# Causal masking of the SSD intra-chunk decay moved from the PE accumulation to the VectorE gating step

A Trainium2 kernel in raw Bass, reviewed for correctness before it was run.

## The reference

~~~python
import jax, jax.numpy as jnp
from jax import lax
import numpy as np
D_MODEL = 1024
BATCH = 1
SEQ = 2048
DEPTH = 1
N_META = 16
EXPAND = 2
D_MIX = EXPAND * D_MODEL
POOL_WINDOWS = (2, 4, 8, 16)
N_POOL_GROUPS = len(POOL_WINDOWS)
D_POOL = D_MIX // 4
POOL_GROUP = D_POOL // N_POOL_GROUPS
MAX_WINDOW = max(POOL_WINDOWS)
D_SSM = D_MIX - D_POOL
SSM_HEAD_DIM = 64
N_SSM_HEADS = D_SSM // SSM_HEAD_DIM
N_SSM_GROUPS = 4
HEADS_PER_GROUP = N_SSM_HEADS // N_SSM_GROUPS
D_STATE = 128
CONV_WIDTH = 4
CHUNK = 128
D_XBC = D_SSM + 2 * N_SSM_GROUPS * D_STATE
D_IN_PROJ = D_POOL + D_SSM + D_XBC + N_SSM_HEADS
META_PAD = (-N_META) % CHUNK
D_FF = 4 * D_MODEL
EPS = 1e-5
kernel_name = "hymba_pool_ssd_hybrid"
def rms_norm(x, w):
    x32 = x.astype(jnp.float32)
    y = x32 * lax.rsqrt(jnp.mean(x32 * x32, axis=-1, keepdims=True) + EPS)
    return (y * w.astype(jnp.float32)).astype(x.dtype)
def pool_mixer(u, pool_w, pool_scale):
    bsz, L, _ = u.shape
    ug = u.astype(jnp.float32).reshape(bsz, L, N_POOL_GROUPS, POOL_GROUP)
    csum = jnp.cumsum(ug, axis=1)
    cp = jnp.pad(csum, ((0, 0), (MAX_WINDOW, 0), (0, 0), (0, 0)))
    pos = jnp.arange(L)
    pooled = []
    for gi, w in enumerate(POOL_WINDOWS):
        win_sum = cp[:, MAX_WINDOW:, gi] - cp[:, MAX_WINDOW - w:MAX_WINDOW - w + L, gi]
        count = jnp.minimum(pos + 1, w).astype(jnp.float32)[None, :, None]
        pooled.append(win_sum / count - ug[:, :, gi])
    pooled = jnp.stack(pooled, axis=2)
    mixed = jnp.einsum('blgc,gcd->blgd', pooled, pool_w.astype(jnp.float32))
    out = mixed.reshape(bsz, L, D_POOL) * pool_scale.astype(jnp.float32)
    return out.astype(u.dtype)
def causal_dwconv(x, w, b):
    y = lax.conv_general_dilated(
        x, w[:, None, :].astype(x.dtype), window_strides=(1,),
        padding=[(CONV_WIDTH - 1, 0)], dimension_numbers=('NWC', 'WIO', 'NWC'),
        feature_group_count=x.shape[-1])
    return y + b.astype(x.dtype)
def ssd_chunked(xs, dt, a, bs, cs):
    bsz, T = xs.shape[:2]
    nc = T // CHUNK
    G, R, P, N = N_SSM_GROUPS, HEADS_PER_GROUP, SSM_HEAD_DIM, D_STATE
    x = xs.reshape(bsz, nc, CHUNK, G, R, P)
    d = dt.reshape(bsz, nc, CHUNK, G, R)
    bc = bs.reshape(bsz, nc, CHUNK, G, N)
    cc = cs.reshape(bsz, nc, CHUNK, G, N)
    a_cs = jnp.cumsum(d * a, axis=2)
    xdt = x * d[..., None]
    causal = jnp.tril(jnp.ones((CHUNK, CHUNK), dtype=bool))
    seg = a_cs[:, :, :, None] - a_cs[:, :, None, :]
    decay = jnp.exp(jnp.where(causal[None, None, :, :, None, None], seg, -jnp.inf))
    cb = jnp.einsum('bclgn,bcsgn->bclsg', cc, bc)
    y_diag = jnp.einsum('bclsgr,bcsgrp->bclgrp', cb[..., None] * decay, xdt)
    decay_to_end = jnp.exp(a_cs[:, :, -1:] - a_cs)
    states = jnp.einsum('bclgn,bclgr,bclgrp->bcgrpn', bc, decay_to_end, xdt)
    chunk_decay = jnp.exp(a_cs[:, :, -1])
    def step(carry, inp):
        st, dec = inp
        return carry * dec[..., None, None] + st, carry
    init = jnp.zeros((bsz, G, R, P, N), dtype=xs.dtype)
    _, prev = lax.scan(step, init, (jnp.moveaxis(states, 1, 0), jnp.moveaxis(chunk_decay, 1, 0)))
    prev = jnp.moveaxis(prev, 0, 1)
    y_off = jnp.einsum('bclgn,bcgrpn,bclgr->bclgrp', cc, prev, jnp.exp(a_cs))
    return (y_diag + y_off).reshape(bsz, T, G, R, P)
def ssd_mixer(z, xbc, dt_raw, conv_w, conv_b, dt_bias, a_log, d_skip, ssm_norm_w):
    bsz, L, _ = z.shape
    G, R, P, N = N_SSM_GROUPS, HEADS_PER_GROUP, SSM_HEAD_DIM, D_STATE
    T = L + META_PAD
    xbc_p = jnp.pad(xbc, ((0, 0), (META_PAD, 0), (0, 0)))
    dt_p = jnp.pad(dt_raw, ((0, 0), (META_PAD, 0), (0, 0)))
    xbc_c = jax.nn.silu(causal_dwconv(xbc_p, conv_w, conv_b)).astype(jnp.float32)
    valid = (jnp.arange(T) >= META_PAD)[None, :, None]
    dt = jnp.where(valid, jax.nn.softplus(dt_p.astype(jnp.float32) + dt_bias.astype(jnp.float32)), 0.0)
    xs = xbc_c[..., :D_SSM].reshape(bsz, T, G, R, P)
    bs = xbc_c[..., D_SSM:D_SSM + G * N].reshape(bsz, T, G, N)
    cs = xbc_c[..., D_SSM + G * N:].reshape(bsz, T, G, N)
    a = -jnp.exp(a_log.astype(jnp.float32)).reshape(G, R)
    y = ssd_chunked(xs, dt.reshape(bsz, T, G, R), a, bs, cs)
    y = y + d_skip.astype(jnp.float32).reshape(G, R)[..., None] * xs
    y = y[:, META_PAD:].reshape(bsz, L, G, R * P)
    y = y * jax.nn.silu(z.astype(jnp.float32).reshape(bsz, L, G, R * P))
    y = y * lax.rsqrt(jnp.mean(y * y, axis=-1, keepdims=True) + EPS)
    y = y * ssm_norm_w.astype(jnp.float32).reshape(G, R * P)
    return y.reshape(bsz, L, D_SSM).astype(z.dtype)
def setup_inputs(seed: int = 0) -> dict:
    key = jax.random.key(seed)
    ks = jax.random.split(key, 20)
    f32 = jnp.float32
    nrm = lambda k, shape, s: jax.random.normal(k, shape, f32) * s
    dt0 = jnp.exp(jax.random.uniform(ks[8], (DEPTH, N_SSM_HEADS), f32, np.log(1e-3), np.log(1e-1)))
    return {
        "x": nrm(ks[0], (BATCH, SEQ, D_MODEL), 1.0),
        "meta": nrm(ks[1], (N_META, D_MODEL), 1.0),
        "norm_mix_w": 1.0 + nrm(ks[2], (DEPTH, D_MODEL), 0.05),
        "w_in": nrm(ks[3], (DEPTH, D_MODEL, D_IN_PROJ), D_MODEL ** -0.5),
        "pool_w": nrm(ks[4], (DEPTH, N_POOL_GROUPS, POOL_GROUP, POOL_GROUP), POOL_GROUP ** -0.5),
        "pool_scale": 1.0 + nrm(ks[5], (DEPTH, D_POOL), 0.1),
        "conv_w": nrm(ks[6], (DEPTH, CONV_WIDTH, D_XBC), CONV_WIDTH ** -0.5),
        "conv_b": nrm(ks[7], (DEPTH, D_XBC), 0.02),
        "dt_bias": dt0 + jnp.log(-jnp.expm1(-dt0)),
        "a_log": jnp.log(jax.random.uniform(ks[9], (DEPTH, N_SSM_HEADS), f32, 1.0, 16.0)),
        "d_skip": 1.0 + nrm(ks[10], (DEPTH, N_SSM_HEADS), 0.1),
        "ssm_norm_w": 1.0 + nrm(ks[11], (DEPTH, D_SSM), 0.05),
        "w_out": nrm(ks[12], (DEPTH, D_MIX, D_MODEL), D_MIX ** -0.5),
        "norm_ffn_w": 1.0 + nrm(ks[13], (DEPTH, D_MODEL), 0.05),
        "w_ff1": nrm(ks[14], (DEPTH, D_MODEL, D_FF), D_MODEL ** -0.5),
        "w_ff2": nrm(ks[15], (DEPTH, D_FF, D_MODEL), D_FF ** -0.5),
        "norm_f_w": 1.0 + nrm(ks[16], (D_MODEL,), 0.05),
    }
def reference(x, meta, norm_mix_w, w_in, pool_w, pool_scale, conv_w, conv_b, dt_bias, a_log,
              d_skip, ssm_norm_w, w_out, norm_ffn_w, w_ff1, w_ff2, norm_f_w):
    bsz = x.shape[0]
    h = jnp.concatenate(
        [jnp.broadcast_to(meta[None].astype(x.dtype), (bsz, N_META, D_MODEL)), x], axis=1)
    for i in range(DEPTH):
        hn = rms_norm(h, norm_mix_w[i])
        proj = jnp.einsum('bld,de->ble', hn, w_in[i])
        u = proj[..., :D_POOL]
        z = proj[..., D_POOL:D_POOL + D_SSM]
        xbc = proj[..., D_POOL + D_SSM:D_POOL + D_SSM + D_XBC]
        dt_raw = proj[..., D_POOL + D_SSM + D_XBC:]
        y_pool = pool_mixer(u, pool_w[i], pool_scale[i])
        y_ssm = ssd_mixer(z, xbc, dt_raw, conv_w[i], conv_b[i], dt_bias[i], a_log[i],
                          d_skip[i], ssm_norm_w[i])
        y = jnp.concatenate([y_pool, y_ssm], axis=-1)
        h = h + jnp.einsum('ble,ed->bld', y, w_out[i])
        hn = rms_norm(h, norm_ffn_w[i])
        ff = jnp.square(jax.nn.relu(jnp.einsum('bld,df->blf', hn, w_ff1[i])))
        h = h + jnp.einsum('blf,fd->bld', ff, w_ff2[i])
    out = rms_norm(h, norm_f_w)
    return out[:, N_META:]
_drawn_inputs = setup_inputs
def setup_inputs(seed=0):
    import zlib
    import numpy as np
    out = dict(_drawn_inputs(seed))
    spreads = {}
    factors = {'meta': 2.752, 'conv_b': 2.846}
    for name, (base, spread) in spreads.items():
        noise = np.random.default_rng([zlib.crc32(name.encode()), seed]).standard_normal(out[name].shape)
        drawn = base * np.exp(spread * noise) if base else spread * noise
        out[name] = __import__('jax').numpy.asarray(drawn.astype(out[name].dtype))
    for name, factor in factors.items():
        out[name] = (out[name] * factor).astype(out[name].dtype)
    return out
~~~

## The kernel before

This version passed the check below.

Parts that the change does not touch are left out, as marked.

~~~python
from contextlib import ExitStack
import concourse.bass as bass
from concourse import mybir
P = 128
D_MODEL, SEQ, N_META = 1024, 2048, 16
D_POOL, D_SSM, HEAD = 512, 1536, 64
GROUPS, HEADS_PER_GROUP = 4, 6
HEADS = GROUPS * HEADS_PER_GROUP
GW = HEADS_PER_GROUP * HEAD
D_FF = 4096
EPS = 1e-5
FAR = -1e30
COL_Z, COL_X = D_POOL, D_POOL + D_SSM
COL_B = COL_X + D_SSM
COL_C = COL_B + GROUPS * P
COL_DT = COL_C + GROUPS * P
TB = 512
BLOCKS = SEQ // TB
CH = TB // P
KT = D_MODEL // P
CONV_TILES = (D_SSM + 2 * GROUPS * P) // P
STEPS = GROUPS * CH
UNITS_G = 8
U_POOL = GROUPS * UNITS_G
U_OUT = U_POOL + D_POOL // P
UNITS = U_OUT + 16
RING = 4
UPS = U_OUT
OUT_ORDER = (2, 3, 4, 5, 0, 1, 6, 7)
PAIRS = D_FF // (2 * P)
FIRST = (1, 6, 2, 7, 5, 4, 3)
SECOND = (1, 6, 7, 5, 3, 4, 2)
LEFT = {1: "11", 6: "s2", 2: "12", 7: "s3", 5: "s1", 4: "22", 3: "s4"}
RIGHT = {1: "11", 6: "t2", 2: "21", 7: "t3", 5: "t1", 4: "t4", 3: "22"}
QUARTERS = ("11", "12", "22", "21")
LEFT_SUMS = ("s1", "s2", "s3", "s4")
RIGHT_SUMS = ("t1", "t2", "t3", "t4")
GOES_ON = (6, 7, 3)
INTO = {1: (("11", 1),), 6: (("12", 1),), 7: (("21", 1), ("22", 1)), 5: (("22", 1),),
        3: (("12", 1),), 4: (("21", -1),), 2: (("11", 1),)}
LOW_ON_DVE = (1, 3, 5)
REFILL_ON_POOL = (1, 3, 5)
W_RING = 4
F32 = mybir.dt.float32
F32R = mybir.dt.float32r
ALU = mybir.AluOpType
ACT = mybir.ActivationFunctionType
F_PAR = 5 * TB + 16
F_Z = 2 * F_PAR - 16
F_SIZE = F_Z + 3 * TB
F_NORM_W, F_JUNK = CH * D_MODEL, CH * D_MODEL + 1024
# ... lines 52 to 64 left out
def conv_tile(n):
    g, j = divmod(n, UNITS_G)
    if n >= U_POOL or j >= 5:
        return None
    return [12 + g, 16 + g, 3 * g, 3 * g + 1, 3 * g + 2][j]
def unit_column(n):
# ... lines 71 to 73 left out
    if j >= 5:
        return COL_Z + g * GW + (j - 5) * P
    return COL_X + conv_tile(n) * P
def build(nc, x, meta, norm_mix_w, w_in, pool_w, pool_scale, conv_w, conv_b, dt_bias, a_log,
          d_skip, ssm_norm_w, w_out, norm_ffn_w, w_ff1, w_ff2, norm_f_w, out):
    ctx = ExitStack()
    with ctx:
        def sb(name, shape, dt=F32):
            return ctx.enter_context(nc.sbuf_tensor(name, shape, dt))
        def sem(name):
            return ctx.enter_context(nc.semaphore(name))
# ... lines 85 to 88 left out
        par = sb("par", [P, 132])
        ident = sb("ident", [P, P])
        small = sb("small", [P, 40])
        h_at = nc.sbuf_base
# ... lines 93 to 105 left out
        R0 = nc.sbuf_base
        F = sb("F", [P, F_SIZE])
        pre = sb("pre", [P, 2, TB + 16])
        win_tmp = sb("win_tmp", [P, TB + 16])
        acc = sb("acc", [P, 2, TB + 16])
        E = nc.alloc_sbuf_tensor_at("E", [P, HEADS_PER_GROUP, P], F32, offset=T_lo_at)
        xb = sb("xb", [P, GW + P])
        xdt = sb("xdt", [P, GW])
        xw = sb("xw", [P, GW])
        zs = sb("zs", [P, GW])
        yo = sb("yo", [P, GW])
        ty = sb("ty", [P, GW])
        y = sb("y", [P, GW])
        S = sb("S", [P, GROUPS, GW])
        hist = sb("hist", [P, CONV_TILES, 3])
        phist = sb("phist", [P, 4, 16])
        tri = sb("tri", [P, P])
        ones = sb("ones", [P, P])
        ident_r = sb("ident_r", [P, P], F32R)
        barred = sb("barred", [P, P], F32R)
        pw = sb("pw", [P, 4, P])
        wdt_hi = sb("wdt_hi", [P, KT, HEADS], F32R)
        wdt_lo = sb("wdt_lo", [P, KT, HEADS], F32R)
        acsT = win_tmp[0:56, 0:TB].bitcast(F32R)
        head_of = sb("head_of", [56, 8])
        in_group = sb("in_group", [56, 4])
        not_group = sb("not_group", [56, 4])
        seg_l = sb("seg_l", [120, CH, HEADS_PER_GROUP, P], F32R)
        seg_s = sb("seg_s", [120, 2, TB], F32R)
        NB = CH * HEADS
        dtb = sb("dtb", [P, HEADS])
        dsk = sb("dsk", [P, HEADS])
        expa = sb("expa", [P, HEADS])
        steps_of = E.rearrange("p r l -> p (r l)")
        v, nv, ev, s_, q_, dA, acs, alast = [steps_of[:, i * NB:(i + 1) * NB] for i in range(8)]
        dtt = sb("dtt", [P, NB])
        ea = sb("ea", [P, NB])
        cd = sb("cd", [P, NB])
# ... lines 144 to 172 left out
        h_scr = nc.dram_tensor("h_scr", [SEQ, D_MODEL], F32).ap()
        hT_scr = nc.dram_tensor("hT_scr", [BLOCKS, P, KT, TB], F32).ap()
        hn_scr = nc.dram_tensor("hn_scr", [len(RIGHT_SUMS), P, 4, TB], F32).ap()
        T_scr = nc.dram_tensor("T_scr", [2, 4, 7, P, 4, TB], F32).ap()
        bank = [ctx.enter_context(nc.psum_tensor(f"bank{i}", [P, 512], F32)) for i in range(4)]
        decay_ps = ctx.enter_context(nc.psum_tensor("bank45", [P, 2, 512], F32))
        bank += [decay_ps[:, 0, :], decay_ps[:, 1, :]]
        bank += [ctx.enter_context(nc.psum_tensor(f"bank{i}", [P, 512], F32)) for i in (6, 7)]
        W_CONV, W_BIAS, W_NMIX, W_NFFN, W_PSC, W_NSSM = 0, 80, 100, 108, 116, 120
# ... lines 182 to 186 left out
        def per_head(t, c, g, rows=P):
            o = c * HEADS + g * HEADS_PER_GROUP
            return t[0:rows, o:o + HEADS_PER_GROUP].unsqueeze(2).to_broadcast(
                [rows, HEADS_PER_GROUP, HEAD])
        def by_head(t):
            return t.rearrange("p (r d) -> p r d", d=HEAD)
# ... lines 193 to 236 left out
        xw_ready = sig("xw_ready", STEPS)
        g_ready = sig("g_ready", STEPS)
        yoff_ps = sig("yoff_ps", STEPS)
        yo_ready = sig("yo_ready", STEPS)
# ... lines 241 to 283 left out
        m_feat_ps, m_staged = sem("m_feat_ps"), sem("m_staged")
        p_x, p_sumsq, p_rstd, p_xn = sem("p_x"), sem("p_sumsq"), sem("p_rstd"), sem("p_xn")
        p_ps, p_hi, p_lo = sem("p_ps"), sem("p_hi"), sem("p_lo")
        win = w_in[0]
        pick = acc[0:56, 0, 0:HEADS]
        m_in = F[0:16, 0:1024]
        m_n = F[0:16, 1024:2048]
        m_tok = F[0:16, 0:2048]
        m_hT = F[:, 2048:2176].rearrange("p (k t) -> p k t", t=16)
        TILES = 16
        m_acc = F[:, 2560:2816].rearrange("p (m t) -> p m t", t=16)
        m_pre = F[:, 2880:3184].rearrange("p (m t) -> p m t", t=19)
        m_th = F[:, 3264:3520].rearrange("p (m t) -> p m t", t=16)
        m_tmp = F[:, 3584:3840].rearrange("p (m t) -> p m t", t=16)
        m_feat = bank[2][:, 0:256].rearrange("p (m t) -> p m t", t=16)
        m_rest = bank[3][:, 128:256].rearrange("p (m t) -> p m t", t=16)
        m_xw = F[0:16, 4096:4096 + D_SSM]
        wdt = F[:, 6084:6276].rearrange("p (k c) -> p k c", c=HEADS)
        below = F[:, 5956:6084]
        prow = F[:, 5700:5956].rearrange("p (s c) -> p s c", c=P)
        def m_bank(m):
            return bank[(4, 5, 6, 7, 0, 1)[m // 4]]
        def m_stage(j):
            o = (0, 512, 1024, 1536, 2880, 3392)[j]
            return F[0:16, o:o + 512]
        def softplus_first(dve, src, rows, n, bias):
            steps = dve
            steps.link(nc.vector.tensor_tensor(v[0:rows, 0:n], src, bias, ALU.add))
            return nc.vector.scalar_tensor_tensor(nv[0:rows, 0:n], v[0:rows, 0:n], -1.0,
                                                  v[0:rows, 0:n], ALU.mult, ALU.min)
        def softplus_rest(steps, rows, n, chunks, part=None):
            R, N = slice(0, rows), slice(0, n)
            if part in (0, None):
                steps.link(nc.vector.tensor_scalar(q_[R, N], ev[R, N], 2.0, None, ALU.add))
                steps.link(nc.vector.reciprocal(s_[R, N], q_[R, N]))
                steps.link(nc.vector.tensor_tensor(s_[R, N], s_[R, N], ev[R, N], ALU.mult))
                steps.link(nc.vector.tensor_tensor(q_[R, N], s_[R, N], s_[R, N], ALU.mult))
                steps.link(nc.vector.tensor_scalar(nv[R, N], q_[R, N], 1.0 / 17, None, ALU.mult))
            for k in {0: (15,), 1: (13, 11, 9, 7), 2: (5, 3)}.get(part, (15, 13, 11, 9, 7, 5, 3)):
                steps.link(nc.vector.scalar_tensor_tensor(nv[R, N], nv[R, N], 1.0 / k, q_[R, N],
                                                          ALU.add, ALU.mult))
            if part in (0, 1):
                return None
            steps.link(nc.vector.scalar_tensor_tensor(nv[R, N], nv[R, N], 1.0, s_[R, N],
                                                      ALU.add, ALU.mult))
            steps.link(nc.vector.tensor_scalar(v[R, N], v[R, N], 0.0, None, ALU.max))
            steps.link(nc.vector.scalar_tensor_tensor(dtt[R, N], nv[R, N], 2.0, v[R, N],
                                                      ALU.mult, ALU.add))
            three = "p (c h) -> p c h"
            return nc.vector.scalar_tensor_tensor(
                dA[R, N].rearrange(three, h=HEADS), dtt[R, N].rearrange(three, h=HEADS), -1.0,
                expa[R, :].unsqueeze(1).to_broadcast([rows, chunks, HEADS]), ALU.mult, ALU.mult)
        def put(sp, N, src):
            sp.dma_start(raw[:, N % RING, :].rearrange("p (k c) -> p k c", c=src.shape[2]),
# ... lines 338 to 356 left out
        with nc.Block() as block:
# ... lines 358 to 383 left out
                        sp.dma_start(h[:, :, :], x[0, 0:TB, :].rearrange(
                            "(t p) d -> p t d", p=P)).then_inc(p_x, 16)
                    if m >= RING:
                        sp.wait_ge(meta_used, m - RING + 1)
                    meta_unit(m)
                for n in range(RING):
                    sp.wait_ge(meta_used, 24 - RING + n + 1)
                    put(sp, n, in_unit(n))
            @block.gpsimd
            def _(pool):
                pool.memset(ident[:, :], 0.0).then_inc(c_pool, 1)
                pool.memset(ones[:, :], 1.0).then_inc(c_pool, 1)
                pool.memset(eps[:, :], EPS)
                pool.memset(neg_half[:, :], -0.5).then_inc(c_pool, 1)
                pool.wait_ge(c_pool, 3)
                pool.affine_select(out=ident[:, :], in_=ident[:, :], compare_op=ALU.not_equal,
                                   fill=1.0, base=0, pattern=[[-1, P]], channel_multiplier=1
                                   ).then_inc(c_pool, 1)
                pool.affine_select(out=below[:, :], in_=ones[:, :], compare_op=ALU.is_gt,
                                   fill=0.0, base=0, pattern=[[-1, P]], channel_multiplier=1)
                pool.affine_select(out=tri[:, :], in_=ones[:, :], compare_op=ALU.is_ge,
                                   fill=0.0, base=0, pattern=[[1, P]], channel_multiplier=-1
                                   ).then_inc(c_pool, 1)
                pool.wait_ge(c_act, 1)
                pool.tensor_tensor(rstd[0:16, 0:1], ss[0:16, 0:1], eps[0:16, 0:1], ALU.add
                                   ).then_inc(c_pool, 1)
                pool.wait_ge(c_pool, 6)
                pool.tensor_tensor(rstd[0:16, 1:2], rstd[0:16, 0:1], neg_half[0:16, 0:1],
                                   ALU.pow).then_inc(c_pool, 1)
                pool.wait_ge(p_sumsq, CH)
                pool.tensor_tensor(ssf[:, :], ssf[:, :], eps[:, :], ALU.add).then_inc(p_rstd, 1)
                pool.wait_ge(p_rstd, 1)
                pool.tensor_tensor(r2[:, :], ssf[:, :], neg_half[:, :], ALU.pow
                                   ).then_inc(p_rstd, 1)
                low_part(pool, 0)
                low_part(pool, 1)
            @block.scalar
            def _(act):
# ... lines 422 to 457 left out
            def _(pe):
                pe.wait_ge(c_pool, 5)
                pe.wait_ge(rows_loaded, 16 * 6)
                nc.tensor.transpose(bank[1][:, 0:120], prow[0:120, 0, :], ident[0:120, 0:120])
                nc.tensor.transpose(bank[1][:, 120:132], prow[0:12, 1, :], ident[0:12, 0:12]
                                    ).then_inc(c_pe, 1)
                pe.wait_ge(c_act, 2)
                for k in range(KT):
                    mm = nc.tensor.transpose(bank[2][:, 16 * k:16 * k + 16],
                                             m_n[:, k * P:(k + 1) * P], ident[0:16, 0:16])
                mm.then_inc(c_pe, 1)
                pe.wait_ge(c_vec, 4)
# ... lines 470 to 474 left out
                def to_features(j):
                    pe.wait_ge(m_staged, j + 1)
                    dst = m_feat if j < 4 else m_rest
                    for i in range(4):
                        mm = nc.tensor.transpose(dst[:, (4 * j + i) % TILES, :],
                                                 m_stage(j)[:, i * P:(i + 1) * P],
                                                 ident[0:16, 0:16])
                    return mm
                for m in range(CONV_TILES + 4):
# ... lines 484 to 492 left out
                    if 8 <= m < 16:
# ... lines 494 to 497 left out
                        for t in range(CH):
                            mm = nc.tensor.transpose(bank[2 + k % 2][:, t * P:(t + 1) * P],
                                                     h[:, t, k * P:(k + 1) * P], ident[:, :])
                        mm.then_inc(p_ps, 1)
                    if m == 16:
                        pe.wait_ge(p_lo, KT)
                        pe.wait_ge(c_vec, 6)
                        nc.tensor.matmul(bank[3][0:16, 32:32 + HEADS], tri[0:16, 0:16],
                                         dA[0:16, 0:HEADS], start=True, stop=True)
                        nc.tensor.matmul(bank[3][0:16, 64:64 + HEADS], ones[0:16, 0:16],
                                         dA[0:16, 0:HEADS], start=True, stop=True
                                         ).then_inc(c_pe, 1)
                        for j in range(4):
                            mm = to_features(j)
                        mm.then_inc(m_feat_ps, 1)
                    if m == 20:
                        pe.wait_ge(c_vec, 9)
                        for i in range(TILES):
                            mm = nc.tensor.transpose(
                                bank[4 + i // 4][0:16, (i % 4) * P:(i % 4 + 1) * P],
                                m_acc[:, i, :], ident[:, :])
                        mm.then_inc(c_pe, 1)
                pe.wait_ge(c_vec, 11)
                for g in range(GROUPS):
                    mm = nc.tensor.matmul(bank[4 + g][:, 0:GW],
                                          m_tok[:, D_SSM + g * P:D_SSM + (g + 1) * P],
                                          m_xw[:, g * GW:(g + 1) * GW], start=True, stop=True)
                    mm.then_inc(c_pe, 1)
                to_features(4)
                to_features(5).then_inc(m_feat_ps, 1)
            @block.vector
            def _(dve):
                steps = Steps(dve, sem("m_step"))
                nc.vector.memset(win_tmp[:, :], 0.0).then_inc(c_vec, 1)
                nc.vector.memset(m_pre, 0.0)
                nc.vector.memset(seg_l[:, :, :, :].bitcast(F32), 0.0)
                nc.vector.memset(seg_s[:, :, :].bitcast(F32), 0.0)
                steps.link(nc.vector.memset(pick, 0.0))
                dve.wait_ge(c_pool, 5)
                nc.vector.tensor_copy(ident_r[:, :], ident[:, :])
                nc.vector.tensor_scalar(barred[:, :], below, FAR, None, ALU.mult)
                nc.vector.tensor_copy(pick[0:24, :], ident[0:24, 0:24])
                steps.link(nc.vector.tensor_copy(pick[32:56, :], ident[32:56, 32:56]))
                nc.vector.tensor_reduce(head_of[:, 0:HEADS_PER_GROUP],
                                        pick.rearrange("p (g r) -> p r g", g=GROUPS),
                                        mybir.AxisListType.X, ALU.add)
                steps.link(nc.vector.tensor_reduce(
                    in_group[:, :], pick.rearrange("p (g r) -> p g r", g=GROUPS),
                    mybir.AxisListType.X, ALU.add))
                nc.vector.tensor_scalar(not_group[:, :], in_group[:, :], -1.0, None, ALU.mult)
                per_row = head_of[:, 0:HEADS_PER_GROUP]
                nc.vector.tensor_copy(
                    seg_l[64:120, :, :, :],
                    per_row.unsqueeze(1).unsqueeze(3).to_broadcast([56, CH, HEADS_PER_GROUP, P])
                    ).then_inc(c_vec, 1)
                dve.wait_ge(c_pe, 1)
                nc.vector.tensor_scalar(par[:, 0:100], bank[1][:, 0:100], 0.5, None, ALU.mult)
                nc.vector.tensor_copy(par[:, 100:132], bank[1][:, 100:132]).then_inc(c_vec, 1)
                dve.wait_ge(c_vec, 3)
                dve.wait_ge(c_pe, 2)
                nc.vector.tensor_tensor(
                    m_hT, bank[2][:, 0:128].rearrange("p (k t) -> p k t", t=16),
                    par[:, W_NMIX:W_NMIX + KT].unsqueeze(2).to_broadcast([P, KT, 16]),
                    ALU.mult).then_inc(c_vec, 1)
                dve.wait_ge(c_pe, 3)
# ... lines 563 to 590 left out
                for k in range(4):
                    o = W_CONV + CONV_TILES * k
                    wk = par[:, o:o + TILES].unsqueeze(2).to_broadcast([P, TILES, 16])
                    dst = m_acc if k == 0 else m_tmp
                    steps.link(nc.vector.tensor_tensor(dst, m_pre[:, :, k:k + 16], wk, ALU.mult))
                    if k:
                        steps.link(nc.vector.tensor_tensor(m_acc, m_acc, m_tmp, ALU.add))
                nc.vector.tensor_tensor(
                    m_acc, m_acc, par[:, W_BIAS:W_BIAS + TILES].unsqueeze(2).to_broadcast(
                        [P, TILES, 16]), ALU.add).then_inc(c_vec, 1)
                nc.vector.tensor_copy(hist[:, 0:TILES, :], m_feat[:, :, 13:16])
# ... lines 602 to 614 left out
                nc.vector.tensor_tensor(
                    by_head(m_xw), by_head(m_tok[:, 0:D_SSM]),
                    dtw[0:16, 0:HEADS].unsqueeze(2).to_broadcast([16, HEADS, HEAD]), ALU.mult
                    ).then_inc(c_vec, 1)
                stage(5)
                for g in range(GROUPS):
                    dve.wait_ge(c_pe, 6 + g)
                    nc.vector.tensor_copy(S[:, g, :], bank[4 + g][:, 0:GW])
                dve.wait_ge(m_feat_ps, 2)
                nc.vector.tensor_copy(hist[:, TILES:CONV_TILES, :], m_rest[:, 0:4, 13:16])
# ... lines 625 to 631 left out
        LAST = BLOCKS - 1
        PROD = 7 * PAIRS
        PRODS = 2 * PROD
# ... lines 635 to 681 left out
        RIGHT_HIGH_AT = {(0, 6): 0, (1, 0): 1, (1, 1): 2, (1, 2): 3, (1, 3): 4, (1, 4): 5, (1, 6): 6}
# ... lines 683 to 685 left out
        H_AFTER = ((0, 4), (0, 5), (0, 6), (1, 0))
        def bank1(p, m):
            return bank[4 * (p % 2) + BANK1[m]][:, :]
        QX = 4 * 7
# ... lines 690 to 693 left out
        FINAL = {STEPS2 - 4: 1, STEPS2 - 3: 1, STEPS2 - 2: 0, STEPS2 - 1: 0}
# ... lines 695 to 707 left out
        with nc.Block() as block:
# ... lines 709 to 1055 left out
            def _(act):
                def evac(b, n):
# ... lines 1058 to 1062 left out
                    if ct is not None:
# ... lines 1064 to 1066 left out
                        nc.scalar.activation(acc[:, s, 0:TB], ps, ACT.Identity, scale=w3,
                                             bias=par[:, W_BIAS + ct:W_BIAS + ct + 1])
                        hist_read.wait(act, b, sum(conv_tile(m) is not None for m in range(n + 1)))
                        nc.scalar.activation(hist[:, ct, :], ps[:, TB - 3:TB], ACT.Copy)
                        nc.scalar.activation(pre[:, s, 3:3 + TB], ps, ACT.Copy
# ... lines 1072 to 1159 left out
                for b in range(BLOCKS):
# ... lines 1161 to 1185 left out
                    for q, g, c, n1, n2 in mixer_plan():
# ... lines 1187 to 1197 left out
                        nc.scalar.activation(
                            E[:, :, :].rearrange("p (j r) l -> p j (r l)", j=2),
                            decay_ps[:, :, 0:GW], ACT.Exp).then_inc(exp_ready.sem, 1)
                        if c == 0 and g + 1 < GROUPS:
                            negated_sums(b, g + 1)
# ... lines 1203 to 1349 left out
                for g in range(PRODS):
# ... lines 1351 to 1361 left out
                    n = {0: 4 * p - 1, 3: 4 * p, 5: 4 * p + 1, 6: 4 * p + 2}.get(i)
                    if n is not None:
                        relu_square(n)
                    r = g - PROD + 6
# ... lines 1366 to 1383 left out
            def _(pe):
# ... lines 1385 to 1417 left out
                def norm_transposes(b, k):
# ... lines 1419 to 1421 left out
                    for t in range(CH):
                        mm = nc.tensor.transpose(bank[2 + k % 2][:, t * P:(t + 1) * P],
                                                 xn[:, t, k * P:(k + 1) * P], ident[:, :])
                    mm.then_inc(hn_ps.sem, 1)
                def h_transposes(b, k, dst):
                    h_scaled.wait(pe, b, CH)
                    for t in range(CH):
                        mm = nc.tensor.transpose(dst[:, t * P:(t + 1) * P],
                                                 h[:, t, k * P:(k + 1) * P], ident[:, :])
                    mm.then_inc(hT_ps.sem, 1)
                def slot1(b, q, g, c):
                    cols = slice(c * P, (c + 1) * P)
                    if q == 0:
                        down_add.wait(pe, b, 0)
                    if g == 0:
                        seg_l_ready.wait(pe, b, c + 1)
                    if c == 0:
                        seg_s_ready.wait(pe, b, g + 1)
                    exp_ready.wait(pe, b, q)
                    for j in range(2):
                        nc.tensor.matmul(
                            bank[4 + j][:, 0:GW].rearrange("p (r l) -> p r l", l=P),
                            ident_r[:, :], barred[:, :].unsqueeze(1).to_broadcast([P, 3, P]),
                            start=True, stop=False)
                    for j in range(2):
                        mm = nc.tensor.matmul(
                            bank[4 + j][:, 0:GW].rearrange("p (r l) -> p r l", l=P),
                            seg_s[:, g % 2, cols], seg_l[:, c, 3 * j:3 * j + 3, :],
                            start=False, stop=True)
                    mm.then_inc(ab_ps.sem, 1)
                    if c == 0:
                        up_out.wait(pe, b, g * UNITS_G + 5)
                    xb_ready.wait(pe, b, q)
                    if q:
                        yT_lo.wait(pe, b, q - 1)
                    for i, j in enumerate((2, 3, 4, 0)):
                        mm = nc.tensor.transpose(bank[2][:, i * P:(i + 1) * P],
                                                 group_tile(g, j)[:, cols], ident[:, :])
                    mm.then_inc(xb_ps.sem, 1)
                    g_ready.wait(pe, b, q)
                    zs_ready.wait(pe, b, q)
                    if c == 0:
                        up_out.wait(pe, b, (g + 1) * UNITS_G)
                    for i in range(3):
                        nc.tensor.transpose(bank[3][:, i * P:(i + 1) * P],
                                            group_tile(g, 5 + i)[:, cols], ident[:, :])
                    nc.tensor.matmul(bank[3][:, GW:GW + P], group_tile(g, 0)[:, cols],
                                     group_tile(g, 1)[:, cols], start=True, stop=True
                                     ).then_inc(zc_ps.sem, 1)
                def y_offset(b, q, g, c):
                    state_ready.wait(pe, b, q)
                    nc.tensor.matmul(bank[7][:, 0:GW], group_tile(g, 1)[:, c * P:(c + 1) * P],
                                     S[:, g, :], start=True, stop=True).then_inc(yoff_ps.sem, 1)
                def y_transposes(b, q):
                    yn_ready.wait(pe, b, q + 1)
                    for i in range(3):
                        mm = nc.tensor.transpose(bank[2][:, i * P:(i + 1) * P],
                                                 y[:, i * P:(i + 1) * P], ident[:, :])
                    mm.then_inc(yT_ps.sem, 1)
                def slot3(b, q):
                    g_ready.wait(pe, b, q + 1)
                    xw_ready.wait(pe, b, q + 1)
                    gated.wait(pe, b, q)
                    for r in range(HEADS_PER_GROUP):
                        mm = nc.tensor.matmul(bank[6][:, r * HEAD:(r + 1) * HEAD], E[:, r, :],
                                              xdt[:, r * HEAD:(r + 1) * HEAD],
                                              start=True, stop=True)
                    mm.then_inc(ydiag_ps.sem, 1)
                    yo_ready.wait(pe, b, q + 1)
                    nc.tensor.matmul(bank[7][:, 0:GW], xb[:, GW:GW + P], xw[:, :],
                                     start=True, stop=True).then_inc(state_ps.sem, 1)
                for b in range(BLOCKS):
                    hn_lo.wait(pe, b, 0)
# ... lines 1495 to 1501 left out
                    for n in range(UNITS_G):
                        if n == 0:
# ... lines 1504 to 1506 left out
                            for c in range(CH):
                                mm = nc.tensor.transpose(bank[3][:, c * HEADS:(c + 1) * HEADS],
                                                         win_tmp[0:HEADS, c * P:(c + 1) * P],
                                                         ident[0:HEADS, 0:HEADS])
                            mm.then_inc(dt_raw.sem, 1)
                            continue
# ... lines 1513 to 1522 left out
                        if n == 6:
                            if b:
                                hT_ready.wait(pe, b - 1, KT - 1)
                            dA_ready.wait(pe, b, 1)
                            nc.tensor.matmul(bank[2][:, 128:128 + NB], tri[:, :], dA[:, :],
                                             start=True, stop=True)
                            nc.tensor.matmul(bank[2][:, 256:256 + NB], ones[:, :], dA[:, :],
                                             start=True, stop=True).then_inc(cs_ready.sem, 1)
                        if n == 7:
                            acs_ready.wait(pe, b, 1)
                            if b:
                                hT_ready.wait(pe, b - 1, KT)
                            for c in range(CH):
                                mm = nc.tensor.transpose(bank[3][0:HEADS, c * P:(c + 1) * P],
                                                         acs[:, c * HEADS:(c + 1) * HEADS],
                                                         ident[:, :])
                            mm.then_inc(acsT_ps.sem, 1)
                    for q, g, c, n1, n2 in mixer_plan():
                        if n1 is not None:
                            unit(b, n1)
                        if q:
# ... lines 1544 to 1557 left out
                    for d in range(2):
                        for u, kp in enumerate(OUT_ORDER):
# ... lines 1560 to 1568 left out
                            if d == 0 and u < 2:
                                for i in (2 * u, 2 * u + 1):
                                    up_out.wait(pe, b, U_POOL + i + 1)
                                    if i == 0:
                                        yT_lo.wait(pe, b, STEPS - 1)
                                        g_ready.wait(pe, b, STEPS)
                                    elif i >= 2:
                                        mix_lo.wait(pe, b, i - 1)
                                    nc.tensor.matmul(bank[2 + i % 2][:, :], pw[:, i, :],
                                                     F[:, i * TB:(i + 1) * TB], start=True,
                                                     stop=True).then_inc(mix_ps.sem, 1)
                            if d == 0 and u == 2:
                                mix_lo.wait(pe, b, 3)
# ... lines 1582 to 1656 left out
            def _(dve):
                steps = Steps(dve, dve_sem)
                def taps(b, n):
                    ct = None if n is None else conv_tile(n)
                    if ct is None:
                        return
                    s = n % 2
# ... lines 1664 to 1672 left out
                def finish(b, n):
                    if n is None:
                        return
                    s = n % 2
                    ct = conv_tile(n)
                    if n < U_POOL:
                        if ct is not None:
                            k = sum(conv_tile(m) is not None for m in range(n + 1))
                            th_ready.wait(dve, b, k)
                        else:
# ... lines 1683 to 1694 left out
                    E_ = TB + 16
# ... lines 1696 to 1718 left out
                def y_finish(b, q):
# ... lines 1720 to 1723 left out
                    zs_ready.wait(dve, b, q + 1)
                    steps.link(nc.vector.tensor_tensor(y[:, :], bank[6][:, 0:GW], ty[:, :],
                                                       ALU.add))
                    nc.vector.tensor_tensor(y[:, :], y[:, :], zs[:, :], ALU.mult
                                            ).then_inc(gated.sem, 1)
                def state_add(b, q):
                    g = q // CH
                    state_ps.wait(dve, b, q + 1)
                    scd_ready.wait(dve, b, q + 1)
                    nc.vector.tensor_tensor(S[:, g, :], bank[7][:, 0:GW], S[:, g, :], ALU.add
                                            ).then_inc(state_ready.sem, 1)
                def y_low(b, q):
# ... lines 1736 to 1752 left out
                for b in range(BLOCKS):
                    for n in range(UNITS_G):
                        taps(b, n)
                        if n == 0:
                            dt_raw.wait(dve, b, 1)
                            steps.link(nc.vector.tensor_tensor(
                                v[:, :].rearrange("p (c h) -> p c h", h=HEADS),
                                bank[3][:, 0:NB].rearrange("p (c h) -> p c h", h=HEADS),
                                dtb[:, :].unsqueeze(1).to_broadcast([P, CH, HEADS]), ALU.add))
                            nc.vector.scalar_tensor_tensor(nv[:, :], v[:, :], -1.0, v[:, :],
                                                           ALU.mult, ALU.min
                                                           ).then_inc(nv_ready.sem, 1)
                        if n == 2:
# ... lines 1766 to 1781 left out
                    for q, g, c, n1, n2 in mixer_plan():
                        if c == 0:
                            finish(b, pending)
                        if q == 0:
# ... lines 1786 to 1789 left out
                            acsT_lo_ready.wait(dve, b, 1)
                            for k in range(CH):
                                nc.vector.tensor_tensor(
                                    seg_l[0:56, k, :, :],
                                    acsT[:, k * P:(k + 1) * P].bitcast(F32).unsqueeze(1
                                        ).to_broadcast([56, HEADS_PER_GROUP, P]),
                                    head_of[:, 0:HEADS_PER_GROUP].unsqueeze(2).to_broadcast(
                                        [56, HEADS_PER_GROUP, P]), ALU.mult
                                    ).then_inc(seg_l_ready.sem, 1)
                            gains_ready.wait(dve, b, 1)
                            steps.link(nc.vector.tensor_tensor(dtw[:, :], dtt[:, :], dte[:, :],
                                                               ALU.mult))
                        if q:
                            y_finish(b, q - 1)
                        taps(b, n1)
                        if q:
                            state_add(b, q - 1)
                        zs_ready.wait(dve, b, q + 1)
                        nc.vector.tensor_tensor(
                            E[:, :, :], E[:, :, :],
                            bank[3][:, GW:GW + P].unsqueeze(1).to_broadcast(
                                [P, HEADS_PER_GROUP, P]), ALU.mult).then_inc(g_ready.sem, 1)
                        xb_ready.wait(dve, b, q + 1)
                        nc.vector.tensor_tensor(by_head(xdt[:, :]), by_head(xb[:, 0:GW]),
                                                per_head(dtt, c, g), ALU.mult)
                        nc.vector.tensor_tensor(by_head(xw[:, :]), by_head(xb[:, 0:GW]),
                                                per_head(dtw, c, g), ALU.mult
                                                ).then_inc(xw_ready.sem, 1)
                        if c:
                            finish(b, pending)
                        finish(b, n1)
                        yoff_ps.wait(dve, b, q + 1)
                        ty_ready.wait(dve, b, q)
                        ssy_ready.wait(dve, b, q)
                        nc.vector.tensor_tensor(by_head(yo[:, :]), by_head(bank[7][:, 0:GW]),
                                                per_head(ea, c, g), ALU.mult
                                                ).then_inc(yo_ready.sem, 1)
                        taps(b, n2)
                        if q:
                            y_low(b, q - 1)
# ... lines 1830 to 1981 left out
_INS = ['x', 'meta', 'norm_mix_w', 'w_in', 'pool_w', 'pool_scale', 'conv_w', 'conv_b', 'dt_bias',
        'a_log', 'd_skip', 'ssm_norm_w', 'w_out', 'norm_ffn_w', 'w_ff1', 'w_ff2', 'norm_f_w']
def kernel(**inputs):
# ... lines 1985 to 1990 left out
    for name in _INS:
        a = np.ascontiguousarray(inputs[name])
        arrays[f"in_{name}"] = a
        args.append(nc.dram_tensor(f"in_{name}", a.shape, mybir.dt.from_np(a.dtype),
                                   kind="ExternalInput").ap())
    args.append(nc.dram_tensor("out", (1, SEQ, D_MODEL), F32, kind="ExternalOutput").ap())
# ... lines 1997 to 2000 left out
~~~

## The change

The intra-chunk decay was masked by accumulating an identity-times-`barred` matmul into banks 4 and 5 before the segment-sum matmul. This version drops that pair of matmuls, along with `ident_r`, `barred`, `below` and `FAR`. The segment sums go to PSUM unmasked, and VectorE builds `cb`, the C·B product multiplied by `tri`, once per step. One `scalar_tensor_tensor` then clamps the exponential at 1 and multiplies it by `cb`, so non-causal entries become zero and PE does less work per step.

~~~diff
--- before.py
+++ after.py
@@ -8,9 +8,8 @@
 HEADS = GROUPS * HEADS_PER_GROUP
 GW = HEADS_PER_GROUP * HEAD
 D_FF = 4096
 EPS = 1e-5
-FAR = -1e30
 COL_Z, COL_X = D_POOL, D_POOL + D_SSM
 COL_B = COL_X + D_SSM
 COL_C = COL_B + GROUPS * P
 COL_DT = COL_C + GROUPS * P
@@ -120,10 +119,9 @@
         hist = sb("hist", [P, CONV_TILES, 3])
         phist = sb("phist", [P, 4, 16])
         tri = sb("tri", [P, P])
         ones = sb("ones", [P, P])
-        ident_r = sb("ident_r", [P, P], F32R)
-        barred = sb("barred", [P, P], F32R)
+        cb = sb("cb", [P, P])
         pw = sb("pw", [P, 4, P])
         wdt_hi = sb("wdt_hi", [P, KT, HEADS], F32R)
         wdt_lo = sb("wdt_lo", [P, KT, HEADS], F32R)
         acsT = win_tmp[0:56, 0:TB].bitcast(F32R)
@@ -298,9 +296,8 @@
         m_feat = bank[2][:, 0:256].rearrange("p (m t) -> p m t", t=16)
         m_rest = bank[3][:, 128:256].rearrange("p (m t) -> p m t", t=16)
         m_xw = F[0:16, 4096:4096 + D_SSM]
         wdt = F[:, 6084:6276].rearrange("p (k c) -> p k c", c=HEADS)
-        below = F[:, 5956:6084]
         prow = F[:, 5700:5956].rearrange("p (s c) -> p s c", c=P)
         def m_bank(m):
             return bank[(4, 5, 6, 7, 0, 1)[m // 4]]
         def m_stage(j):
@@ -398,10 +395,8 @@
                 pool.wait_ge(c_pool, 3)
                 pool.affine_select(out=ident[:, :], in_=ident[:, :], compare_op=ALU.not_equal,
                                    fill=1.0, base=0, pattern=[[-1, P]], channel_multiplier=1
                                    ).then_inc(c_pool, 1)
-                pool.affine_select(out=below[:, :], in_=ones[:, :], compare_op=ALU.is_gt,
-                                   fill=0.0, base=0, pattern=[[-1, P]], channel_multiplier=1)
                 pool.affine_select(out=tri[:, :], in_=ones[:, :], compare_op=ALU.is_ge,
                                    fill=0.0, base=0, pattern=[[1, P]], channel_multiplier=-1
                                    ).then_inc(c_pool, 1)
                 pool.wait_ge(c_act, 1)
@@ -533,10 +528,8 @@
                 nc.vector.memset(seg_l[:, :, :, :].bitcast(F32), 0.0)
                 nc.vector.memset(seg_s[:, :, :].bitcast(F32), 0.0)
                 steps.link(nc.vector.memset(pick, 0.0))
                 dve.wait_ge(c_pool, 5)
-                nc.vector.tensor_copy(ident_r[:, :], ident[:, :])
-                nc.vector.tensor_scalar(barred[:, :], below, FAR, None, ALU.mult)
                 nc.vector.tensor_copy(pick[0:24, :], ident[0:24, 0:24])
                 steps.link(nc.vector.tensor_copy(pick[32:56, :], ident[32:56, 32:56]))
                 nc.vector.tensor_reduce(head_of[:, 0:HEADS_PER_GROUP],
                                         pick.rearrange("p (g r) -> p r g", g=GROUPS),
@@ -1438,17 +1431,12 @@
                     if c == 0:
                         seg_s_ready.wait(pe, b, g + 1)
                     exp_ready.wait(pe, b, q)
                     for j in range(2):
-                        nc.tensor.matmul(
-                            bank[4 + j][:, 0:GW].rearrange("p (r l) -> p r l", l=P),
-                            ident_r[:, :], barred[:, :].unsqueeze(1).to_broadcast([P, 3, P]),
-                            start=True, stop=False)
-                    for j in range(2):
                         mm = nc.tensor.matmul(
                             bank[4 + j][:, 0:GW].rearrange("p (r l) -> p r l", l=P),
                             seg_s[:, g % 2, cols], seg_l[:, c, 3 * j:3 * j + 3, :],
-                            start=False, stop=True)
+                            start=True, stop=True)
                     mm.then_inc(ab_ps.sem, 1)
                     if c == 0:
                         up_out.wait(pe, b, g * UNITS_G + 5)
                     xb_ready.wait(pe, b, q)
@@ -1804,12 +1792,14 @@
                         taps(b, n1)
                         if q:
                             state_add(b, q - 1)
                         zs_ready.wait(dve, b, q + 1)
-                        nc.vector.tensor_tensor(
-                            E[:, :, :], E[:, :, :],
-                            bank[3][:, GW:GW + P].unsqueeze(1).to_broadcast(
-                                [P, HEADS_PER_GROUP, P]), ALU.mult).then_inc(g_ready.sem, 1)
+                        steps.link(nc.vector.tensor_tensor(cb[:, :], bank[3][:, GW:GW + P],
+                                                           tri[:, :], ALU.mult))
+                        nc.vector.scalar_tensor_tensor(
+                            E[:, :, :], E[:, :, :], 1.0, cb[:, :].unsqueeze(1).to_broadcast(
+                                [P, HEADS_PER_GROUP, P]), ALU.min, ALU.mult
+                            ).then_inc(g_ready.sem, 1)
                         xb_ready.wait(dve, b, q + 1)
                         nc.vector.tensor_tensor(by_head(xdt[:, :]), by_head(xb[:, 0:GW]),
                                                 per_head(dtt, c, g), ALU.mult)
                         nc.vector.tensor_tensor(by_head(xw[:, :]), by_head(xb[:, 0:GW]),
~~~

## The check

The check is the build for the chip, then a run in the instruction-level simulator with its race detector on. The run must end, and the outputs must be finite and agree with the reference within bounds. The ways it can end:

A. it passes
B. a data race: two accesses to the same memory (SBUF, PSUM or DRAM) that nothing orders, a PSUM bank conflict among them
C. a semaphore race: a wait that different increments can meet, or an increment or clear that is not ordered with a wait and can change what the wait sees
D. deadlock or hang: instructions wait on each other for ever, whether the build finds the cycle, the simulator stops, or the run times out
E. NaN or inf turns up in an output or on the way
F. wrong values: finite, but they differ from the reference by more than the check allows
G. a read of memory that was never written or still holds another tile's data, or an access out of bounds
H. the build refuses the kernel: no space, an operand or instruction that the hardware rules do not allow, or a check of the builder such as low-precision accumulation
I. the chip stops the program with an error

## The review, before the run

**Mask orientation.** In `slot1`, `seg_s` is stationary and `seg_l` is moving, so `E` is laid out as [s, r, l]. The C·B product has `group_tile(g, 0)` (B) stationary, so it is [s, l] as well. `tri` keeps ones where l - p >= 0, which is the causal set. The old `below` was p - l > 0, its exact complement. Safe.

**PSUM banks 4 and 5.** The remaining matmul per bank has `start=True, stop=True` and writes all 384 columns that Exp reads. `exp_ready.wait(pe, b, q)` still precedes the overwrite, and `ab_ps` is still incremented once per step, on the second bank's matmul. Safe.

**PSUM bank 3.** `zs_ready.wait(dve, b, q + 1)` precedes the new `tensor_tensor`, as it preceded the old multiply. That instruction has one PSUM input and one SBUF input. `g_ready` fires on the following instruction, so PE cannot overwrite the C·B product early. Safe.

**`cb`.** DVE is its only writer and reader. `steps.link(...)` orders the write before the `scalar_tensor_tensor`. The next step's write comes after that read in DVE order, with further links in `y_finish` between. Safe.

**Semaphore counts.** The removed `affine_select` into `below` carried no increment, so `c_pool` still reaches 5 at `tri`. The two removed DVE setup instructions carried none either. `g_ready` still rises once per step. Safe.

**Shapes and operands.** The broadcast `[P, HEADS_PER_GROUP, P]` form is the one used before, all operands are fp32, and every start partition is 0. `scalar_tensor_tensor` with a broadcast second input already appears in `softplus_rest`. Safe.

**SBUF layout.** One 512-byte tensor replaces two, so there is no space problem. Tensors after `cb` move down by 512 bytes. `tri` now stays live until the last mixer step rather than only until the `n == 6` cumulative-sum matmul. The later overlays are not shown; its neighbours `S`, `hist` and the old `barred` were also live late, so a race there is possible but unlikely.

**Numerics: the least trusted place.** The Exp from `decay_ps[:, :, 0:GW]` into `E` now sees non-causal entries. With A negative, `a_cs` decreases along the chunk, so for s > l the argument is positive, up to the sum of dt·|A| over 127 positions.

- `dt_bias` corresponds to dt0 log-uniform in [0.001, 0.1], and |A| is uniform in [1, 16].
- `dt_raw` has a standard deviation near 1, so mean dt is about 1.6·dt0.
- The largest argument per chunk is roughly 127 · 1.6 · dt0 · |A|.
- For dt0 = 0.05 and |A| = 12 this is about 122. The extreme head is near 300.
- fp32 exp overflows at about 88.7, which needs dt0·|A| above roughly 0.43.
- About one head in seven meets that, so around three of the 24 are expected to. The chance that none does is only a few percent.

So the ScalarE instruction almost surely writes +inf into `E` in the corner s near 127, l near 0. Previously those entries were exp(-1e30) = 0 and every intermediate was finite.

The later arithmetic is sound. `ALU.min` with 1.0 turns inf into 1, and multiplying by the zero in `cb` gives 0, so no inf·0 arises. Causal entries are at most 1 up to rounding, so the clamp does not change them materially. If only outputs were examined, the values would agree with the reference.

The infinity nevertheless exists in SBUF between the Exp and the clamp. A simulator that rejects a non-finite instruction result stops at the Exp, before DVE can repair it. No line clamps the PSUM argument before Exp, so this suspicion cannot be closed from the code. Clamping the exponent to at most 0 before Exp, or keeping the additive bar, would close it.

Chances: A 36%, B 4%, C 1%, D 1%, E 52%, F 3%, G 1%, H 2%, I 0%.

Forecast: E.

## The result

The version produced NaN or inf.

~~~text
NonfiniteError: dt.float32@bank45_set:[[1024, 128], [512, 2], [1, 384]]_acted has 18 nonfinite elements, 0.018310546875%
~~~

## Why

**The fault.** The change removes the only thing that kept the exponent of the non-causal entries at or below zero. In `slot1`, the matmul of `ident_r` with `barred` used to add -1e30 to every entry with s > l, and the segment-sum matmul accumulated on top with `start=False`. Now the segment sums stand alone with `start=True, stop=True`, and ScalarE reads them directly:

`E[:, :, :].rearrange("p (j r) l -> p j (r l)", j=2), decay_ps[:, :, 0:GW], ACT.Exp`

**The arithmetic.** The argument at [s, r, l] is a_cs[l] - a_cs[s] for head r. The reference has `a = -jnp.exp(...)` and a non-negative `dt`, so `a_cs` falls along the chunk. The argument is therefore at most zero on the causal side and positive for s > l. It is largest at s near 127 and l near 0. fp32 exp overflows near 88.7, which a head reaches over 127 steps once its mean dt·|A| is about 0.70. With mean dt near 1.6·dt0, that is dt0·|A| of about 0.43, and the drawn ranges allow up to 1.6.

**The message.** It names `bank45` with pattern `[[1024, 128], [512, 2], [1, 384]]`. That is 128 partitions, two banks and 384 columns, exactly `decay_ps[:, :, 0:GW]`. The pattern covers 98304 elements, and 18 of them are 0.018310546875%. The suffix `_acted` fits the result of the Exp.

A count of 18 fits a corner overflow. If one head were responsible, the pairs at least k apart number (128-k)(129-k)/2, which is 15 for k = 123 and 21 for k = 122. That would mean about 0.72 per step, just past the threshold. A region of PSUM left unwritten would not be this small: each matmul covers three heads by 128 columns, and two of them fill all 384 columns of both banks.

**Why the new lines do not prevent it.** `ALU.min` with 1.0 and the product with `cb` run on VectorE after the Exp has produced its result. They would turn an infinity into 1 and then 0, but the check stops at the Exp. The clamp sits on the wrong side of the exponential.

**Unrelated lines.** Building `cb` from `bank[3]` and `tri`, and the order given by `steps.link`, play no part in the message. Removing `below`, `ident_r` and `FAR` matters only because the bar needs them.

**Smallest repair (not run).** No repair is shown. The one the evidence supports is to restore the additive bar, with the old multiply in place of `cb` and the new masking: `FAR`, `ident_r`, `barred`, `below`, their set-up lines, and the pair of matmuls with `start=True, stop=False` followed by the segment sums with `start=False, stop=True`. The version with those lines passed, and the bar makes the argument hugely negative before Exp, so it should remove the cause. The new DVE masking is redundant once the bar is back.

Another way is to limit the PSUM values to at most 0 before Exp. That also removes the overflow, but it adds an instruction on banks 4 and 5 and an ordering between PE, VectorE and ScalarE. It is not run either.

**Not settled.** The message does not give the block, group, chunk or heads, nor whether the 18 values are +inf or NaN. The positive argument makes +inf the natural reading. Whether the outputs would have agreed with the reference was never reached.

## On a chip

Probably only the checker objects: by the code, `ALU.min` with 1.0 and the zero in `cb` would turn an oversized or infinite value into 0 before it is used. The Trainium skill's page "ScalarE: Activation LUTs" gives +Inf for an Exp of +Inf but not the result for a finite argument past overflow, and no chip run is shown, so this rests mainly on the code.

## The review in hindsight

The forecast was right. The deciding step was to follow the non-causal entries through the Exp once the bar was gone: "for s > l the argument is positive", then to bound that argument from the input ranges and compare it with 88.7. The review also separated the value that is finally used from the one that exists in between: "The infinity nevertheless exists in SBUF between the Exp and the clamp."

The count of 18 is compatible with its overflow estimate but does not test the figure of dt0·|A| near 0.43. The 36% left on A was more doubt than the page called for: the review asked whether a simulator rejects a non-finite intermediate, but the check's own list says NaN or inf "in an output or on the way". The arithmetic and the safe findings hold as far as the run shows.

## What to carry to other kernels

When a mask moves from before an exponential to after it, bound the exponent of the masked entries from the input ranges, because those entries are now really computed. A later clamp followed by a multiplication by zero can make the final value right and still leave a non-finite intermediate, which this check rejects; without the clamp, infinity times zero is NaN. For a decay exp(a[l] - a[s]) with a falling along the chunk and s > l discarded, the discarded side is the growing side, so mask the argument before Exp, or clamp it there and still mask the result, since a clamp at 0 alone leaves 1 in those entries.
